# A change to a kernel

A Trainium2 kernel in raw Bass. Each change is traced through the code before it is run; then its result is given, and at the end why.

## The inputs

From the reference program:

~~~python
D_MODEL = 1024
BATCH = 1
SEQ = 1024
DEPTH = 2
DEC_BATCH = 8
DEC_SEQ = 1
PAST_LEN = 4096
PAGE_SIZE = 128
N_META = 16
N_A_LAYERS = DEPTH // 2
N_B_LAYERS = DEPTH - N_A_LAYERS
POOL_WINDOWS = (2, 4, 8, 16)
N_POOL_GROUPS = len(POOL_WINDOWS)
POOL_GROUP = D_MODEL // N_POOL_GROUPS
POOL_HIST = max(POOL_WINDOWS) - 1
N_HEADS = 8
QK_NOPE = 128
QK_ROPE = 64
V_HEAD = 128
Q_LORA = 384
KV_LORA = 256
ROPE_THETA = 10000.0
D_FF = -(-8 * D_MODEL // (3 * 256)) * 256
ALPHA = (2 * DEPTH) ** 0.25
BETA = (8 * DEPTH) ** -0.25
Q_BLOCK = 128
LN_EPS = 1e-5
RMS_EPS = 1e-6
SM_SCALE = (QK_NOPE + QK_ROPE) ** -0.5
kernel_name = "yoco_pool_mla_decoder_step"
_drawn_inputs = setup_inputs
def setup_inputs(seed: int = 0) -> dict:
    key = jax.random.key(seed)
    ks = jax.random.split(key, 24)
    n_pages = PAST_LEN // PAGE_SIZE
    n_used = DEC_BATCH * n_pages
    n_pool_pages = n_used + n_used // 4
    def nrm(k, shape, scale):
        return jax.random.normal(k, shape, jnp.float32) * scale
    page_table = jax.random.permutation(ks[5], n_pool_pages)[:n_used].reshape(DEC_BATCH, n_pages).astype(jnp.int32)
    return {
        'x_prompt': nrm(ks[0], (BATCH, SEQ, D_MODEL), 1.0),
        'x_sample': nrm(ks[1], (DEC_BATCH, DEC_SEQ, D_MODEL), 1.0),
        'state_pool': nrm(ks[2], (N_A_LAYERS, DEC_BATCH, POOL_HIST, D_MODEL), 1.0),
        'cache_ckv': nrm(ks[3], (n_pool_pages, PAGE_SIZE, KV_LORA), 1.0),
        'cache_kpe': nrm(ks[4], (n_pool_pages, PAGE_SIZE, QK_ROPE), 1.0),
        'page_table': page_table,
        'meta_tokens': nrm(ks[6], (N_META, D_MODEL), 1.0),
        'ln_g': 1.0 + nrm(ks[7], (DEPTH, 2, D_MODEL), 0.01),
        'ln_b': nrm(ks[8], (DEPTH, 2, D_MODEL), 0.01),
        'pool_w': nrm(ks[9], (N_A_LAYERS, N_POOL_GROUPS, POOL_GROUP, POOL_GROUP), POOL_GROUP ** -0.5 * BETA),
        'pool_scale': 1.0 + nrm(ks[10], (N_A_LAYERS, D_MODEL), 0.1),
        'w_gate': nrm(ks[11], (DEPTH, D_MODEL, D_FF), D_MODEL ** -0.5),
        'w_up': nrm(ks[12], (DEPTH, D_MODEL, D_FF), D_MODEL ** -0.5),
        'w_down': nrm(ks[13], (DEPTH, D_FF, D_MODEL), D_FF ** -0.5 * BETA),
        'wq_a': nrm(ks[14], (N_B_LAYERS, D_MODEL, Q_LORA), D_MODEL ** -0.5),
        'q_norm': 1.0 + nrm(ks[15], (N_B_LAYERS, Q_LORA), 0.01),
        'wq_b': nrm(ks[16], (N_B_LAYERS, Q_LORA, N_HEADS * (QK_NOPE + QK_ROPE)), Q_LORA ** -0.5),
        'wo': nrm(ks[17], (N_B_LAYERS, N_HEADS * V_HEAD, D_MODEL), (N_HEADS * V_HEAD) ** -0.5 * BETA),
        'wkv_a': nrm(ks[18], (D_MODEL, KV_LORA + QK_ROPE), D_MODEL ** -0.5),
        'kv_norm': 1.0 + nrm(ks[19], (KV_LORA,), 0.01),
        'wkv_b': nrm(ks[20], (KV_LORA, N_HEADS, QK_NOPE + V_HEAD), KV_LORA ** -0.5),
    }
def setup_inputs(seed=0):
    import zlib
    import numpy as np
    out = dict(_drawn_inputs(seed))
    spreads = {}
    factors = {'cache_ckv': 5.899,
     'cache_kpe': 8.0,
     'ln_g': 2.744,
     'ln_b': 2.685,
     'q_norm': 8.0,
     'kv_norm': 5.781}
    for name, (base, spread) in spreads.items():
        noise = np.random.default_rng([zlib.crc32(name.encode()), seed]).standard_normal(out[name].shape)
        drawn = base * np.exp(spread * noise) if base else spread * noise
        out[name] = __import__('jax').numpy.asarray(drawn.astype(out[name].dtype))
    for name, factor in factors.items():
        out[name] = (out[name] * factor).astype(out[name].dtype)
    return out
~~~

## The kernel

This version passes the check below. Parts that the changes do not touch are left out, as marked.

~~~python
from contextlib import ExitStack
import numpy as np
import concourse.bass as bass
from concourse import mybir
from concourse.alu_op_type import AluOpType as ALU
F32 = mybir.dt.float32
F32R = mybir.dt.float32r
I32 = mybir.dt.int32
ACT = mybir.ActivationFunctionType
AX = mybir.AxisListType
P = 128
BANK = 512
# ... lines 13 to 36 left out
def kept_constants(n_heads, n_samples, past, half, scale):
# ... lines 38 to 44 left out
    rows = np.arange(64)
# ... lines 46 to 99 left out
class Sems:
    STAGES = ("mix", "ffn0", "att", "ffn1")
    def __init__(self, ctx, nc, tiles, steps):
        self.ctx, self.nc, self.made = ctx, nc, {}
        rows = tiles + 1
        every = {n: rows for n in ("stats", "root", "scale", "normed", "gained", "rows")}
        every.update({n: 2 * tiles + 1 for n in ("turned", "turned_hi", "turned_lo")})
        every.update(gain_in=32, norm_steps=7 * rows + 2, unit_done=2 * rows, unit_taken=2 * rows)
# ... lines 108 to 114 left out
    def shared(self, name):
        stage, _, rest = name.partition("_")
        if stage not in self.STAGES:
            return name, 0
        before = self.STAGES[:self.STAGES.index(stage)]
        return rest, sum(self.totals[b].get(rest, 0) for b in before)
    def __getitem__(self, name):
        name, _ = self.shared(name)
# ... lines 123 to 127 left out
class Chain:
    def __init__(self, eng, sem, base=0):
        self.eng, self.sem, self.base, self.n = eng, sem, base, 0
    def link(self, ins):
        ins.then_inc(self.sem, 1)
        self.n += 1
        self.eng.wait_ge(self.sem, self.base + self.n)
def wait_apart(eng, k):
    eng.sem_inc(k.s["apart"], 1)
def hi_part(act, hi, src, scale=1.0):
    return act.activation(hi, src, ACT.Copy, scale=scale)
def lo_part(dve, lo, src, hi, scale=None):
    if scale is None:
        return dve.tensor_tensor(lo, src, hi.bitcast(F32), ALU.subtract)
    return dve.scalar_tensor_tensor(out=lo, in0=src, scalar=scale, in1=hi.bitcast(F32),
                                    op0=ALU.mult, op1=ALU.subtract)
# ... lines 144 to 172 left out
def dve_add_unit(dve, k, ph, u, t, e, nt, scaled, chain):
# ... lines 174 to 176 left out
    ps = k.ps[:, unit_bank(2 * t + e), :]
    def add(part):
        if scaled:
            return dve.scalar_tensor_tensor(out=row, in0=row, scalar=ALPHA, in1=part, op0=ALU.mult, op1=ALU.add)
        return dve.tensor_tensor(row, row, part, ALU.add)
    if t < k.tiles:
        add(ps).then_inc(s[ph + "_unit_taken"], 1)
        return
    chain.link(add(ps[0:nt]))
    dve.tensor_tensor(row, row, ps[LO:LO + nt], ALU.add).then_inc(s[ph + "_unit_taken"], 1)
# ... lines 187 to 208 left out
def dve_row_scale(dve, k, ph, t, nt, chain):
# ... lines 210 to 214 left out
    dve.tensor_scalar(k.shift[0:n, col], k.mean_var[0:n, t, 0:1], k.scale[0:n, col], -1.0,
                      ALU.mult, ALU.mult).then_inc(k.s[ph + "_scale"], 1)
# ... lines 217 to 222 left out
def pool_gain_bias(pool, k, ph, t, nt):
# ... lines 224 to 228 left out
    pool.tensor_tensor(row, row, k.gain[0:n, :], ALU.mult).then_inc(k.s[ph + "_gained"], 1)
    pool.wait_ge(*k.s.at(ph + "_gained", t + 1))
    pool.tensor_tensor(row, row, k.bias[0:n, :], ALU.add).then_inc(k.s[ph + "_rows"], 1)
# ... lines 232 to 264 left out
        src = k.ps[:, turn_bank(k, t, 0), 0:k.kc * nt].rearrange("p (j n) -> p j n", j=k.kc)
# ... lines 266 to 270 left out
def act_turned_hi(act, k, ph, t, nt):
    for n, src, hi, _ in turned_parts(k, ph, t, nt):
        act.wait_ge(*k.s.at(ph + "_turned", n + 1))
        hi_part(act, hi, src).then_inc(k.s[ph + "_turned_hi"], 1)
def dve_turned_lo(dve, k, ph, t, nt):
    for n, src, hi, lo in turned_parts(k, ph, t, nt):
        dve.wait_ge(*k.s.at(ph + "_turned_hi", n + 1))
        lo_part(dve, lo, src, hi).then_inc(k.s[ph + "_turned_lo"], 1)
# ... lines 279 to 411 left out
        src = k.ps[:, POOLED_BANKS[half], :].rearrange("p (j n) -> p j n", j=4)
        return (src, k.pooled_hi[:, t % 2, 4 * half:4 * half + 4, :], k.pooled_lo[:, t % 2, 4 * half:4 * half + 4, :])
    src = k.ps[:, POOLED_BANKS[half], 0:4 * nt].rearrange("p (j n) -> p j n", j=4)
    return (src, k.pooled_tail[:, 4 * half:4 * half + 4, 0:nt], k.pooled_tail[:, 4 * half:4 * half + 4, LO:LO + nt])
def mixer_act(act, k):
    s = k.s
    def pooled(t):
        for half in range(2):
# ... lines 420 to 422 left out
            src, hi, _ = pooled_parts(k, t, half)
            hi_part(act, hi, src).then_inc(s["pooled_hi"], 1)
    pooled(0)
    for n in range(2):
        act.wait_ge(s["pool_fold_steps"], 2)
        hi_part(act, k.pool_hi[:, 4 * n:4 * n + 4, :], k.pool_raw[:, 4 * n:4 * n + 4, :]).then_inc(s["pool_w_hi"], 1)
# ... lines 429 to 434 left out
def mixer_dve(dve, k):
    s = k.s
    def pooled(t):
        for half in range(2):
            dve.wait_ge(s["pooled_hi"], 2 * t + half + 1)
            src, hi, lo = pooled_parts(k, t, half)
            lo_part(dve, lo, src, hi).then_inc(s["pooled_lo"], 1)
# ... lines 442 to 445 left out
    for n in range(2):
        dve.wait_ge(s["pool_w_hi"], n + 1)
        lo_part(dve, k.pool_lo[:, 4 * n:4 * n + 4, :], k.pool_raw[:, 4 * n:4 * n + 4, :],
# ... lines 449 to 461 left out
class Ffn:
# ... lines 463 to 467 left out
    def name(self, name):
        return self.ph + "_" + name
    def s(self, name):
        return self.k.s[self.name(name)]
    def part(self, p):
        width = -(-(self.k.seq + self.nt) // (2 * PARTS)) * 2
        return p * width, min((p + 1) * width, self.k.seq + self.nt)
    def pieces(self, p):
        a, b = self.part(p)
# ... lines 477 to 479 left out
    def h_view(self, par, part, slot, piece):
        where, a, b, at = piece
        if where == 0:
            return self.k.h[:, par, part, slot, at:at + b - a]
        return self.k.h_tail[:, par, slot, part * LO:part * LO + b - a]
# ... lines 485 to 497 left out
    def wgu(self, st, c_slot, m, part):
        if self.layer == 1 and isinstance(st, int) and st == 0 and c_slot == 0:
            return self.k.wgu_first[:, m, part]
        return self.k.wgu[:, c_slot, m, part]
    def split_first(self, eng, act):
        for m in range(2):
            hi, lo = (self.wgu(0, 0, m, q).rearrange("p c n -> p (c n)") for q in range(2))
            self.split_tile(eng, 0, m, hi, lo, act)
    def sp(self, sp):
# ... lines 507 to 522 left out
        def body(st, par):
# ... lines 524 to 529 left out
            for n, (kind, c) in enumerate(plan):
# ... lines 531 to 543 left out
    def split_tile(self, eng, st, i, hi, lo, act):
        if act:
            eng.wait_ge(*self.k.s.at(self.name("raw_in%d" % (i % 3)), 16 * (2 * st + i // 3 + 1)))
            hi_part(eng, hi, self.raw(i)).then_inc(self.s("w_hi"), 1)
        else:
            eng.wait_ge(*self.k.s.at(self.name("w_hi"), 6 * st + i + 1))
            lo_part(eng, lo, self.raw(i), hi).then_inc(self.s("w_lo"), 1)
    def split_gate_up(self, eng, st, i, c, slot, act):
        if act and not (isinstance(c, int) and c < 2):
            eng.wait_ge(*self.k.s.at(self.name("gu_done"), PARTS * c - PARTS))
        for m in range(2):
            hi, lo = (self.k.wgu[:, slot, m, q].rearrange("p c n -> p (c n)") for q in range(2))
            self.split_tile(eng, st, i + m, hi, lo, act)
# ... lines 557 to 582 left out
    def gate_up(self, pe, st, slot, p):
        k, ps = self.k, self.k.ps
# ... lines 585 to 593 left out
        a, b = self.part(p)
# ... lines 595 to 602 left out
    def pe(self, pe):
        k, nt, ps = self.k, self.nt, self.k.ps
        def down(group, par, t):
# ... lines 606 to 608 left out
            for e in range(2):
# ... lines 610 to 613 left out
                for c in range(2):
                    w = (k.wd[:, 0, c, cols], k.wd[:, 1, c, cols])
                    if t < k.tiles:
                        rows = slice(t * P, (t + 1) * P)
                        mm = product(pe, out, (k.h[:, par, 0, c, rows], k.h[:, par, 1, c, rows]), w, c == 0, c == 1)
# ... lines 619 to 621 left out
        def down_last(t):
# ... lines 623 to 625 left out
            p = next(p for p in range(PARTS) if min((t + 1) * P, k.seq) <= self.part(p)[1])
            pe.wait_ge(*self.k.s.at(self.name("h_lo"), 2 * (PARTS + 1) * st + self.h_count(PARTS + (p if t < k.tiles else 2))))
            for e in range(2):
# ... lines 629 to 632 left out
                for n in range(4):
# ... lines 634 to 636 left out
                    if t < k.tiles:
                        rows = slice(t * P, (t + 1) * P)
                        mm = product(pe, out, (k.h[:, par, 0, c, rows], k.h[:, par, 1, c, rows]), w, n == 0, n == 3)
# ... lines 640 to 653 left out
    def act(self, act):
        k, nt = self.k, self.nt
        def silu(st, slot, p):
            g = PARTS * slot + p
            n = 2 * PARTS * st + g
            a, b = self.part(p)
# ... lines 660 to 663 left out
        def hidden_hi(st, slot, p, par):
# ... lines 665 to 668 left out
            for piece in self.pieces(p):
                hi_part(act, self.h_view(par, 0, slot, piece), k.hidden[:, g % 2, piece[1]:piece[2]])\
# ... lines 671 to 687 left out
    def dve(self, dve):
        k, nt = self.k, self.nt
        def mul(st, slot, p):
            g = PARTS * slot + p
            n = 2 * PARTS * st + g
            a, b = self.part(p)
# ... lines 694 to 696 left out
            dve.tensor_tensor(k.hidden[:, g % 2, 0:b - a], k.silu[:, g % 2, 0:b - a], k.ps[:, 2 * (g % 2) + 1, 0:b - a],
                              ALU.mult).then_inc(self.s("h_mul"), 1)
        def hidden_lo(st, slot, p, par):
            g = PARTS * slot + p
            dve.wait_ge(*self.k.s.at(self.name("h_hi"), 2 * (PARTS + 1) * st + self.h_count(g)))
            for piece in self.pieces(p):
                lo_part(dve, self.h_view(par, 1, slot, piece), k.hidden[:, g % 2, piece[1]:piece[2]],
# ... lines 704 to 732 left out
    for slot in range(3):
# ... lines 734 to 770 left out
def latent_split(eng, k, n, act):
    s = k.s
    hi, lo = k.lat_w(n)
    if act:
# ... lines 775 to 781 left out
        hi_part(eng, hi, k.lat_raw(n)).then_inc(s["lat_w_hi"], 1)
    else:
        eng.wait_ge(s["lat_w_hi"], n + 1)
        lo_part(eng, lo, k.lat_raw(n), hi).then_inc(s["lat_w_lo"], 1)
def latent_unit(pe, k, u):
# ... lines 787 to 796 left out
    bank = unit_bank(u)
    for kc in range(k.kc):
        hi, lo = k.lat_w(4 * (u // half) + kc // 2)
        wt = (hi[:, kc % 2, :], lo[:, kc % 2, :])
        if t < k.tiles:
            rows = slice(t * P, (t + 1) * P)
            mm = product(pe, k.ps[:, bank, 0:w], (k.xt_hi[:, kc, rows], k.xt_lo[:, kc, rows]), wt,
                         kc == 0, kc == k.kc - 1)
        else:
            mm = product_tail(pe, k.ps[0:LO + nt, bank, 0:w], k.xt_tail[:, kc, 0:LO + nt], wt,
                              kc == 0, kc == k.kc - 1)
    mm.then_inc(s["lat_unit_done"], 1)
def latent_pe(pe, k):
    s, nt = k.s, k.ns + k.nm
    half = k.tiles + 1
    def turn(u):
# ... lines 813 to 817 left out
        for b in range(LAT_BLOCKS):
            mm = pe.transpose(k.ps[:, u % 4, b * n:(b + 1) * n], k.lat_row[0:n, u % 3, b * P:(b + 1) * P],
                              k.ident[0:n, 0:n])
# ... lines 821 to 830 left out
    ps = k.ps[:, u % 4, 0:LAT_BLOCKS * n].rearrange("p (b n) -> p b n", b=LAT_BLOCKS)
# ... lines 832 to 836 left out
def latent_act(act, k):
    s, nt, half = k.s, k.ns + k.nm, k.tiles + 1
    for step in range(latent_tasks(k) + 3):
# ... lines 840 to 842 left out
        if u < latent_tasks(k):
# ... lines 844 to 846 left out
            if u >= 3:
                act.wait_ge(s["lat_turned"], u - 2)
                if u - 3 < half:
                    before = sum(4 if t == k.tiles else 2 for t in range(u - 2) if t % 3 == u % 3)
                    act.wait_ge(s["lat_out%d" % (u % 3)], 16 * before)
# ... lines 852 to 858 left out
        if step >= 3:
            v = step - 3
            act.wait_ge(s["lat_turned"], v + 1)
            src, hi, lo, sample = latent_parts(k, v)
            if v == 0:
                act.wait_ge(s["lat_pads"], 2)
            hi_part(act, hi, src).then_inc(s["lat_hi"], 1)
def latent_dve(dve, k):
    s, nt, half = k.s, k.ns + k.nm, k.tiles + 1
    chain = Chain(dve, s["lat_steps"])
    def take(u):
        t, w = u % half, latent_width(k, u)
        dve.wait_ge(s["lat_unit_done"], u + 1)
        ps = k.ps[:, unit_bank(u), 0:w]
# ... lines 873 to 876 left out
        else:
            chain.link(dve.tensor_copy(k.lat_in[0:nt, u % 2, 0:w], ps[LO:LO + nt]))
            dve.tensor_tensor(k.lat_in[0:nt, u % 2, 0:w], k.lat_in[0:nt, u % 2, 0:w], ps[0:nt], ALU.add)\
               .then_inc(s["lat_unit_taken"], 1)
    def finish(u):
# ... lines 882 to 890 left out
        chain.link(dve.tensor_scalar(k.lat_var[0:n, col], k.lat_ss[0:n, col], 1.0 / rms, RMS_EPS, ALU.mult, ALU.add))
        newton_rsqrt(dve, k.lat_scale[0:n, col], k.lat_root[0:n, col], k.lat_var[0:n, col], k.lat_newton[0:n, col], chain)
        ins = dve.scalar_tensor_tensor(out=out[:, 0:rms], in0=x[:, 0:rms], scalar=k.lat_scale[0:n, col],
                                       in1=gain[0:n, 0:rms], op0=ALU.mult, op1=ALU.mult)
# ... lines 895 to 899 left out
        ins = dve.tensor_tensor(out[:, r:r + 2 * h], x[:, r:r + 2 * h], table[:, 0:2 * h], ALU.mult)
        dve.tensor_tensor(k.rope_tmp[0:n, 0:h], x[:, r + h:r + 2 * h], table[:, 2 * h:3 * h], ALU.mult)
        chain.link(dve.tensor_tensor(k.rope_tmp[0:n, h:2 * h], x[:, r:r + h], table[:, 3 * h:4 * h], ALU.mult))
        chain.link(dve.tensor_tensor(out[:, r:r + 2 * h], out[:, r:r + 2 * h], k.rope_tmp[0:n, 0:2 * h], ALU.add))
        dve.tensor_copy(out[:, r + 2 * h:r + 4 * h], out[:, r:r + 2 * h]).then_inc(s["lat_ready"], 1)
    def lo(u):
        dve.wait_ge(s["lat_hi"], u + 1)
        src, hi, lo, sample = latent_parts(k, u)
        if sample is not None:
            dve.tensor_copy(sample[1], sample[0])
        lo_part(dve, lo, src, hi).then_inc(s["lat_lo"], 1)
    for step in range(latent_tasks(k) + 4):
# ... lines 912 to 919 left out
        if step >= 4:
            lo(step - 4)
def latent_pool(pool, k):
    pool.wait_ge(*k.s.at("ffn0_unit_done", 18 * k.ffn[0].groups))
    end = k.nm + k.seq
    for part in range(2):
        pool.memset(k.lat[:, part, 0:LAT_BLOCKS, end:k.keys].bitcast(F32), 0.0).then_inc(k.s["lat_pads"], 1)
# ... lines 927 to 935 left out
def units_at(k, h, n, place):
# ... lines 937 to 942 left out
    if h % 2 == 0:
        return [(kind, h // 2 + 1 if kind == "qp" else h + 1, t, bank) for kind, t, bank in FOR_ODD.get((n, place), [])
                if kind != "qp" or h + 2 < k.heads]
    return [(kind, (h + 1) // 2 if kind == "v" else h + 1, t, bank) for kind, t, bank in FOR_EVEN.get((n, place), [])]
def unit_numbers(k):
# ... lines 948 to 951 left out
    return {u: i for i, u in enumerate(order)}
# ... lines 953 to 965 left out
def runs_of(fill):
    runs = []
    for place, (b, slot) in enumerate(fill):
        if runs and runs[-1][1] + runs[-1][2] == slot:
            runs[-1][2] += 1
        else:
            runs.append([place, slot, 1])
# ... lines 973 to 975 left out
for _n in range(64):
    for _f in fills_of(_n % 8):
        RUNS_BEFORE.append(RUNS_BEFORE[-1] + len(runs_of(_f)))
# ... lines 979 to 1017 left out
def split_own(eng, k, h, act):
    s = k.s
    for n, (raw, parts) in enumerate(((k.wn_raw(h), k.wn), (k.wk_raw(h), k.wk))):
        if act:
# ... lines 1022 to 1026 left out
            hi_part(eng, parts[:, 0], raw).then_inc(s["own_w_hi"], 1)
        else:
            eng.wait_ge(s["own_w_hi"], 2 * h + n + 1)
            lo_part(eng, parts[:, 1], raw, parts[:, 0]).then_inc(s["own_w_lo"], 1)
def split_rotary(eng, k, j, act):
    s = k.s
    if act:
# ... lines 1034 to 1036 left out
        hi_part(eng, k.wr[:, 0], k.wr_raw(j)).then_inc(s["wr_hi"], 1)
    else:
        eng.wait_ge(s["wr_hi"], j + 1)
        lo_part(eng, k.wr[:, 1], k.wr_raw(j), k.wr[:, 0]).then_inc(s["wr_lo"], 1)
def split_values(eng, k, j, act):
    s = k.s
    if act:
# ... lines 1044 to 1046 left out
        hi_part(eng, k.wv[:, 0], k.wv_raw).then_inc(s["wv_hi"], 1)
    else:
        eng.wait_ge(s["wv_hi"], j + 1)
        lo_part(eng, k.wv[:, 1], k.wv_raw, k.wv[:, 0]).then_inc(s["wv_lo"], 1)
# ... lines 1051 to 1057 left out
def unit_out(k, kind, h, t, bank):
    if kind == "qn":
        cols = slice(t * BANK, (t + 1) * BANK)
        return k.ps[:, bank, :], k.qn[:, h % 2, 0, cols], k.qn[:, h % 2, 1, cols]
    w = k.keys // 3
    cols = slice(t * w, (t + 1) * w)
    return k.ps[:, bank, 0:w], k.kn[:, h % 2, 0, cols], k.kn[:, h % 2, 1, cols]
def values_parts(k, j, t, bank):
    out = k.ps[:, bank, :].rearrange("p (b h e) -> p b h e", b=2, h=2)
# ... lines 1067 to 1074 left out
def heads_pe(pe, k):
# ... lines 1076 to 1078 left out
    def unit(kind, h, t, bank):
        out = k.ps[:, bank, :]
# ... lines 1081 to 1097 left out
        else:
            pe.wait_ge(s["wv_lo"], h + 1)
            for n, b in enumerate((2 * t + 1, 2 * t + 2) if t < 4 else (0,)):
# ... lines 1101 to 1108 left out
    def placed_units(h, n, place):
        for u in units_at(k, h, n, place):
            kind, owner, t, bank = u
# ... lines 1112 to 1137 left out
    def sample_queries(j):
# ... lines 1139 to 1147 left out
        for h in range(2):
            for c in range(2):
                mm = pe.transpose(k.ps[:, 2, (2 * h + c) * P:(2 * h + c + 1) * P], k.wk_raw(2 * j + h)[:, c, :], k.ident)
# ... lines 1151 to 1160 left out
    def new_scores():
        pe.wait_ge(s["sq_taken"], 6 * (k.heads // 2))
        for b in range(k.ns):
            for m in range(3):
                rows = slice(0, 64 if m == 2 else P)
                mm = pe.matmul(k.ps[0:1, 2, 8 * b:8 * b + 8], k.lat_s[rows, m, b:b + 1], k.q_all[rows, :, m, b],
# ... lines 1167 to 1207 left out
    def turn(m, f):
# ... lines 1209 to 1219 left out
        for place, (b, slot) in enumerate(fills[f]):
            c0 = 0 if b == 0 else k.nm + (b - 1) * P
            mm = pe.transpose(k.ps[:, 5 + g % 2, place * P:(place + 1) * P], k.probs[:, m % 2, c0:c0 + P], k.ident)
        mm.then_inc(s["filled"], 1)
    def values(g):
# ... lines 1225 to 1240 left out
        for n, (b, slot) in enumerate(slots):
# ... lines 1242 to 1251 left out
    for m in range(8 * k.heads + 3):
# ... lines 1253 to 1256 left out
        if n % 2 == 0 and m >= 4:
            values((m - 4) // 2)
# ... lines 1259 to 1272 left out
def heads_act(act, k):
    s = k.s
    def unit(u):
        kind, h, t, bank = u
        act.wait_ge(s["hd_unit_done"], k.unit_no[u[:3]] + 1)
        if kind == "qp":
            if h:
                act.wait_ge(s["qp_steps"], 4 * (h - 1) + 2 * t + 2)
            for a in range(4):
                b = a ^ 1
                act.activation(k.swapped[t][32 * a:32 * a + 32, :], k.ps[32 * b:32 * b + 32, bank, :], ACT.Copy)\
                   .then_inc(s["swapped"], 1)
            return
        if kind == "v":
            for src, hi, _ in values_parts(k, h, t, bank):
                hi_part(act, hi, src).then_inc(s["v_hi"], 1)
            return
        src, hi, _ = unit_out(k, kind, h, t, bank)
        hi_part(act, hi, src, k.sm_scale if kind == "qn" else 1.0).then_inc(s["hd_unit_hi"], 1)
    def rotary_query(h):
# ... lines 1293 to 1295 left out
        for t in range(2):
            cols = slice(t * BANK, (t + 1) * BANK)
            rows = slice(64 * half, 64 * half + 64)
            act.wait_ge(s["qp_steps"], 4 * (h // 2) + 2 * t + 2)
            hi_part(act, k.qp[rows, half, cols], k.rotated[rows, t, :]).then_inc(s["qp_hi"], 1)
# ... lines 1301 to 1317 left out
    def turned(m, f):
# ... lines 1319 to 1325 left out
        for place, slot, count in runs_of(fills[f]):
            src, hi, _ = turned_view(k, g, m, place, slot, count)
            hi_part(act, hi, src).then_inc(s["pt_hi"], 1)
# ... lines 1329 to 1370 left out
    src = k.ps[:, 5 + g % 2, place * P:(place + count) * P].rearrange("p (b n) -> p b n", b=count)
    return src, k.pt[:, 0, slot:slot + count, cols], k.pt[:, 1, slot:slot + count, cols]
def heads_dve(dve, k):
    s = k.s
    def unit(u):
        kind, h, t, bank = u
        number = k.unit_no[u[:3]]
        if kind == "qp":
# ... lines 1379 to 1384 left out
            dve.tensor_tensor(rotated, k.ps[:, bank, :], k.rope_cols[:, 0, cols], ALU.mult).then_inc(s["hd_unit_lo"], 1)
            dve.tensor_tensor(k.swapped[t], k.swapped[t], k.rope_cols[:, 1, cols], ALU.mult).then_inc(s["qp_steps"], 1)
            dve.wait_ge(s["hd_unit_lo"], number + 1)
            dve.wait_ge(s["qp_steps"], 4 * h + 2 * t + 1)
            dve.tensor_tensor(rotated, rotated, k.swapped[t], ALU.add).then_inc(s["qp_steps"], 1)
            return
        if kind == "v":
            before = value_ops_before(k, h, t)
            parts = list(values_parts(k, h, t, bank))
            dve.wait_ge(s["v_hi"], before + len(parts))
            for n, (src, hi, lo) in enumerate(parts):
                lo_part(dve, lo, src, hi).then_inc(s["v_lo"], 1)
            dve.wait_ge(s["v_lo"], before + len(parts))
            dve.sem_inc(s["hd_unit_lo"], 1)
            return
        src, hi, lo = unit_out(k, kind, h, t, bank)
        dve.wait_ge(s["hd_unit_hi"], operands_before(number))
        lo_part(dve, lo, src, hi, k.sm_scale if kind == "qn" else None).then_inc(s["hd_unit_lo"], 1)
    def operands_before(number):
        return sum(v <= number for u, v in k.unit_no.items() if u[0] in ("qn", "kn"))
    def rotary_query(h):
        half = h % 2
        rows, others = slice(64 * half, 64 * half + 64), slice(64 - 64 * half, 128 - 64 * half)
        for t in range(2):
            cols = slice(t * BANK, (t + 1) * BANK)
            dve.wait_ge(s["qp_hi"], 2 * h + t + 1)
            lo_part(dve, k.qp[others, half, cols], k.rotated[rows, t, :], k.qp[rows, half, cols]).then_inc(s["qp_lo"], 1)
    def sample_queries(j):
        dve.wait_ge(s["sq_copied"], 5 * j + 4)
        src = k.ps[:, 7, 256:272].rearrange("p (h b) -> p h b", h=2)
        dve.tensor_scalar(k.sq_nope, src, k.sm_scale, None, ALU.mult).then_inc(s["sq_taken"], 1)
        o = KEPT.at["rope_sample"][0]
        cos, sin = k.kept[:, o:o + 1], k.kept[:, o + 1:o + 2]
        dve.tensor_scalar(k.sq_swapped, k.sq_swapped, sin, k.sm_scale, ALU.mult, ALU.mult).then_inc(s["sq_steps"], 1)
        dve.tensor_scalar(k.sq_rotated, k.ps[:, 7, 272:280], cos, k.sm_scale, ALU.mult, ALU.mult).then_inc(s["sq_steps"], 1)
        dve.wait_ge(s["sq_steps"], 3 * j + 2)
        dve.tensor_tensor(k.sq_rotated, k.sq_rotated, k.sq_swapped, ALU.add).then_inc(s["sq_steps"], 1)
# ... lines 1422 to 1428 left out
    def row_max(m):
# ... lines 1430 to 1436 left out
        dve.tensor_tensor(last, last, k.kept[:, o:o + masked], ALU.add).then_inc(s["masked"], 1)
# ... lines 1438 to 1440 left out
    def normalise(m):
# ... lines 1442 to 1446 left out
        dve.tensor_scalar(p, p, k.row_inv[:, m % 2:m % 2 + 1], None, ALU.mult).then_inc(s["p_ready"], 1)
    def turned(m, f):
# ... lines 1449 to 1453 left out
        for place, slot, count in runs_of(fills[f]):
            src, hi, lo = turned_view(k, g, m, place, slot, count)
            lo_part(dve, lo, src, hi).then_inc(s["pt_lo"], 1)
# ... lines 1457 to 1494 left out
def heads_pool(pool, k):
    pool.wait_ge(k.s["lat_unit_done"], latent_tasks(k))
    for part in range(2):
        pool.memset(k.pt[:, part, EXTRA_SLOT, 0:P].bitcast(F32), 0.0).then_inc(k.s["extra_zero"], 1)
        for slot in range(3):
            pool.memset(k.v[:, part, slot, 0, :].bitcast(F32), 0.0).then_inc(k.s["extra_zero"], 1)
    split_rotary(pool, k, 0, False)
    split_own(pool, k, 0, False)
    split_values(pool, k, 0, False)
    split_rotary(pool, k, 1, False)
    split_own(pool, k, 1, False)
    for h in range(k.heads):
        for n in range(8):
# ... lines 1508 to 1515 stand in the diff
    dve.wait_ge(k.s["kept_in"], 16)
    for q in range(4):
        rows = slice(32 * q, 32 * q + 32)
        dve.tensor_scalar(k.block[rows, :], k.pages[rows, q::4], float(32), k.kept[rows, o:o + 1], ALU.mult, ALU.add)\
           .then_inc(k.s["block_ready"], 1)
def decode_steps(step):
    for b in range(8):
        for c in range(CHUNKS):
            step(b, b % 2, c, True, b > 0 or c >= 1, b > 1 or (b == 1 and c >= LAG))
    for c in range(CHUNKS):
        step(8, 0, c, False, c == 0, True)
    for c in range(LAG + 2):
        step(9, 1, c, False, False, c < LAG)
def softmax_of(b):
    return 1 <= b <= 8
def split_outputs(k, eng, b, c, act):
    if b < 8:
        return
    h = c - LAG if b == 8 else c + CHUNKS - LAG
    if not 0 <= h < k.heads:
        return
    if act:
        if h == 0:
            eng.wait_ge(k.s["dpv_done"], 7 * CHUNKS)
        hi_part(eng, k.xt_hi[:, h, 0:k.seq], k.ot[:, h, :]).then_inc(k.s["o_hi"], 1)
    else:
        eng.wait_ge(k.s["o_hi"], h + 1)
        if h == k.heads - 1:
            eng.wait_ge(k.s["dpv_done"], 7 * CHUNKS + 1)
        lo_part(eng, k.xt_lo[:, h, 0:k.seq], k.ot[:, h, :], k.xt_hi[:, h, 0:k.seq]).then_inc(k.s["o_lo"], 1)
def output_of(b):
    return 2 <= b <= 9
def decode_sp(sp, k):
    s = k.s
    for slot in range(3):
# ... lines 1551 to 1555 left out
    for b in range(1, 8):
        sp.wait_ge(s["late_taken"], 2 * b)
        sp.dma_start(k.ckv_new, k.ckv_sample[b:b + 1, 0, :]).then_inc(s["new_in"], 16)
    sp.wait_ge(s["dc_lo"], k.ns * CHUNKS)
    for r in range(2):
        sp.dma_start(k.value_w[:, r], k.wkv_b[r * P:(r + 1) * P, :, P:2 * P]).then_inc(s["value_w_in"], 16)
def decode_pool(pool, k):
# ... lines 1563 to 1571 left out
        for src, dst in ((ckv, k.cache_raw(u % 4)[:, 0:1024]), (kpe, k.cache_raw(u % 4)[:, 1024:1280])):
# ... lines 1573 to 1575 left out
    pool.wait_ge(s["own_w_lo"], 2 * k.heads)
    pool.wait_ge(s["wr_lo"], k.heads // 2)
    pool.wait_ge(s["wv_lo"], k.heads // 2)
    pool.wait_ge(s["sq_done"], k.heads)
    pool.wait_ge(s["sq_taken"], 6 * (k.heads // 2))
    for u in range(2):
        load(u)
    pool.wait_ge(s["hd_unit_done"], len(k.unit_no))
    pool.wait_ge(s["qp_lo"], 2 * k.heads)
    pool.memset(k.band_q.bitcast(F32), 0.0).then_inc(s["band_zero"], 1)
    pool.memset(k.max_col, 0.0).then_inc(s["band_zero"], 1)
    pool.memset(k.xt_tail.bitcast(F32), 0.0).then_inc(s["band_zero"], 1)
# ... lines 1588 to 1596 stand in the diff
    return vb, vc, CHUNKS * vb + vc
def decode_pe(pe, k):
    s = k.s
    def turn_keys(b, c):
        u = CHUNKS * b + c
# ... lines 1602 to 1611 stand in the diff
            mm.then_inc(s["kt_turned"], 1)
    def scores(b, c):
        u = CHUNKS * b + c
        if c == 0:
            pe.wait_ge(s["band_lo"], b + 1)
            if b:
                pe.wait_ge(s["ds_taken"], b)
        win = slice(BAND_HI - 8 * c, BAND_HI - 8 * c + P)
# ... lines 1620 to 1626 stand in the diff
            else:
                for par in range(2):
                    part = out.rearrange("p (m a n) -> p m a n", m=2, a=2)[:, :, par, :]
                    for x in (hi, lo):
                        mm = pe.matmul(part, k.band_q[:, 2 + par, win], x.rearrange("p (m n) -> p m n", m=2),
                                       start=False, stop=c == CHUNKS - 1 and par == 1 and x is lo)
            mm.then_inc(s["kt_used"], 1)
    def values(b, par, c):
        vb, vc, v = before_value(b, c)
# ... lines 1636 to 1646 stand in the diff
        return 1 + 3 * b + n
    def max_row(b):
        pe.wait_ge(s["row_max"], b + 1)
        if b:
            pe.wait_ge(s["late_taken"], 2 * b)
        pe.matmul(k.ps[:, SMALL_BANK, 0:64], k.max_col, k.ident[0:64, 0:64], start=True, stop=True)\
          .then_inc(s["small"], 1)
    def max_spread(b):
        pe.wait_ge(s["max_tiled"], b + 1)
        wait_apart(pe, k)
        pe.matmul(k.ps[0:64, SMALL_BANK, 64:65], k.max_tile, k.one[0:1], start=True, stop=True).then_inc(s["small"], 1)
    def turn_probs(b):
        pe.wait_ge(s["dexp"], b + 1)
        if b:
# ... lines 1661 to 1667 stand in the diff
        pe.wait_ge(s["neg_taken"], b + 1)
        if output_of_late(b):
            pe.wait_ge(s["out_taken"], b)
        pe.wait_ge(s["new_in"], 16 * (b + 1))
        wait_apart(pe, k)
        o = KEPT.at["same_head"][0]
        pe.matmul(k.ps[0:8, SMALL_BANK, 65:66], k.kept[0:64, o:o + 8], k.exp_sum, start=True, stop=False)
        pe.matmul(k.ps[0:8, SMALL_BANK, 65:66], k.new_p, k.one[0:1], start=False, stop=True)
        pe.matmul(k.ps[0:8, SMALL_BANK, 256:512], k.new_p, k.ckv_new, start=True, stop=True)\
          .then_inc(s["small"], 1)
    def output_of_late(b):
        return b >= 1
    def turn_output(b):
        pe.wait_ge(s["out_norm"], b + 1)
        wait_apart(pe, k)
        for r in range(2):
            mm = pe.transpose(k.ps[:, SMALL_BANK, 80 + 8 * r:88 + 8 * r], k.out_rows[:, r * P:(r + 1) * P], k.ident[0:8, 0:8])
# ... lines 1685 to 1689 left out
    def step(b, par, c, keys, sc, va):
# ... lines 1691 to 1694 left out
        if sc:
            if c == 0:
                scores(b - 1, CHUNKS - 1)
# ... lines 1698 to 1701 left out
        if va:
            values(b, par, c)
        if c == 1 and softmax_of(b):
            max_spread(b - 1)
        if c == 4 and output_of(b):
# ... lines 1707 to 1710 left out
    pe.wait_ge(s["out_taken"], k.ns)
    pe.wait_ge(s["value_w_in"], 32)
    for h in range(k.heads):
        for r in range(2):
            mm = pe.matmul(k.ps[:, TAIL_BANK, 8 * h:8 * h + 8], k.value_w[:, r, h, :], k.out_lat[:, :, r, h],
                           start=r == 0, stop=r == 1)
    mm.then_inc(s["tail_out"], 1)
def decode_act(act, k):
    s = k.s
    def step(b, par, c, keys, sc, va):
        def key_hi(m):
            u = CHUNKS * b + c
# ... lines 1723 to 1729 stand in the diff
        if c == 2 and softmax_of(b):
# ... lines 1731 to 1737 stand in the diff
            key_hi(2)
        if c == 0 and keys:
            if b:
                act.wait_ge(s["kt_used"], 3 * CHUNKS * b)
            hi_part(act, k.band_q[:, :, BAND_HI:BAND_HI + 8], k.q_of(b)).then_inc(s["band_hi"], 1)
        if c == 0 and softmax_of(b):
            act.wait_ge(s["kt_used"], 3 * CHUNKS * b)
            act.activation(k.scores_s, k.ps[0:64, SCORE_BANK, :], ACT.Copy).then_inc(s["ds_steps"], 1)
        if c == 1 and softmax_of(b):
            act.wait_ge(s["neg_taken"], b)
            if b >= 2:
                act.wait_ge(s["late_taken"], 2 * (b - 1))
            act.activation(k.probs_s, k.scores_s, ACT.Exp, bias=k.neg_m, scale=1.0, accum_out=k.exp_sum)\
# ... lines 1751 to 1754 left out
        if keys:
            v = CHUNKS * b + c
            if v >= 2 * CHUNKS:
                act.wait_ge(s["dpv_done"], v - 2 * CHUNKS + 1)
            act.wait_ge(s["cache_in%d" % (c % 4)], 32 * (2 * b + c // 4 + 1))
            hi_part(act, k.values[:, par, c, :, 0:256], k.cache_raw(c % 4)[:, 0:1024].rearrange("p (i e) -> p i e", i=4))\
                .then_inc(s["dc_hi"], 1)
        split_outputs(k, act, b, c, True)
    act.wait_ge(s["o_copied"], 4 * k.heads)
    act.wait_ge(s["band_zero"], 3)
    act.wait_ge(s["sq_taken"], 6 * (k.heads // 2))
    decode_steps(step)
def decode_dve(dve, k):
    s = k.s
# ... lines 1769 to 1791 stand in the diff
            dve.wait_ge(s["small"], 1 + 3 * (b - 1) + 1)
            dve.tensor_reduce(k.max_head, k.ps[0:1, SMALL_BANK, 0:64].rearrange("p (c h) -> p h c", c=CHUNKS), AX.X,
                              ALU.max).then_inc(s["dmax_steps"], 1)
            dve.wait_ge(s["dmax_steps"], b)
            tile = k.max_tile.rearrange("p (c h) -> p c h", c=CHUNKS)
            dve.tensor_tensor(tile, k.max_head.unsqueeze(1).to_broadcast([1, CHUNKS, 8]),
                              k.new_s[:, bass.ts(b - 1, 8)].unsqueeze(1).to_broadcast([1, CHUNKS, 8]), ALU.max)\
# ... lines 1799 to 1809 stand in the diff
                .then_inc(s["band_lo"], 1)
        if c == 0 and softmax_of(b):
            dve.wait_ge(s["ds_steps"], b)
            dve.tensor_tensor(k.scores_s, k.scores_s, k.ps[64:128, SCORE_BANK, :], ALU.add).then_inc(s["ds_taken"], 1)
            dve.wait_ge(s["ds_taken"], b)
            dve.tensor_reduce(k.max_col[:, 0:1], k.scores_s, AX.X, ALU.max).then_inc(s["row_max"], 1)
        if c == 1 and softmax_of(b):
            dve.wait_ge(s["small"], 1 + 3 * (b - 1) + 2)
            dve.tensor_scalar(k.neg_m, k.ps[0:64, SMALL_BANK, 64:65], -1.0, None, ALU.mult).then_inc(s["neg_taken"], 1)
            if b > 1:
                dve.wait_ge(s["new_p"], b - 1)
            dve.wait_ge(s["max_tiled"], b)
            dve.tensor_tensor(k.new_diff, k.new_s[:, bass.ts(b - 1, 8)], k.max_tile[:, 0:8], ALU.subtract)\
               .then_inc(s["new_d"], 1)
        if c == 4 and output_of(b):
            dve.wait_ge(s["out_turned"], b - 1)
            dve.tensor_copy(k.out_of(b - 2), k.ps[:, SMALL_BANK, 80:96]).then_inc(s["out_taken"], 1)
        if c == 4 and softmax_of(b):
            dve.wait_ge(s["small"], 1 + 3 * (b - 1) + 3)
            dve.reciprocal(k.sum_inv, k.ps[0:8, SMALL_BANK, 65:66]).then_inc(s["late_taken"], 1)
            dve.tensor_copy(k.new_out, k.ps[0:8, SMALL_BANK, 256:512]).then_inc(s["late_taken"], 1)
        if keys:
            dve.wait_ge(s["dc_hi"], CHUNKS * b + c + 1)
            lo_part(dve, k.values[:, par, c, :, 256:512], k.cache_raw(c % 4)[:, 0:1024].rearrange("p (i e) -> p i e", i=4),
                    k.values[:, par, c, :, 0:256]).then_inc(s["dc_lo"], 1)
        split_outputs(k, dve, b, c, False)
    decode_steps(step)
def samples_operand(dve, k):
    s = k.s
    dve.wait_ge(s["tail_out"], 1)
    src = k.ps[:, TAIL_BANK, 0:64].rearrange("p (h b) -> p h b", h=k.heads)
    dve.tensor_copy(k.xt_tail[:, :, 0:k.ns], src).then_inc(s["o_tail"], 1)
    dve.wait_ge(s["o_tail"], 1)
    lo_part(dve, k.xt_tail[:, :, LO:LO + k.ns], src, k.xt_tail[:, :, 0:k.ns]).then_inc(s["o_tail"], 1)
def project_sp(sp, k):
    s = k.s
    sp.wait_ge(s["dc_lo"], k.ns * CHUNKS)
# ... lines 1847 to 1856 left out
def project_split(eng, k, act):
    s = k.s
    for c in range(k.heads):
        if act:
            eng.wait_ge(s["wo_in%d" % (c % 3)], 16 * (c // 3 + 1))
            hi_part(eng, k.wo[:, 0, c, :], k.raw[:, c % 3, :]).then_inc(s["wo_hi"], 1)
        else:
            eng.wait_ge(s["wo_hi"], c + 1)
            lo_part(eng, k.wo[:, 1, c, :], k.raw[:, c % 3, :], k.wo[:, 0, c, :]).then_inc(s["wo_lo"], 1)
def project_pe(pe, k):
    s, ns = k.s, k.ns
    def units(t):
        for e in range(2):
# ... lines 1870 to 1876 left out
            for c in range(k.heads):
# ... lines 1878 to 1880 left out
                if t < k.tiles:
                    rows = slice(t * P, (t + 1) * P)
                    mm = product(pe, out, (k.xt_hi[:, c, rows], k.xt_lo[:, c, rows]), w, c == 0, c == k.heads - 1)
# ... lines 1884 to 1887 left out
def project_act(act, k):
    act.wait_ge(k.s["dpv_done"], k.ns * CHUNKS)
# ... lines 1890 to 1900 left out
def trunk(nc, k):
# ... lines 1902 to 1912 left out
    with ExitStack() as ctx:
# ... lines 1914 to 1919 left out
        k.ps = ctx.enter_context(nc.psum_tensor("ps", [P, 8, BANK], F32))
# ... lines 1921 to 1958 left out
        LAT_W = [(XT + at, XT + at + 2 * (k.kv_w if n < 4 else k.q_w)) for n, at in
                 enumerate((4096, 5376, 10976, 12512, 0, 1536, 3072, 4096))]
# ... lines 1961 to 2007 left out
        k.values, k.key_t, k.band_q, k.prob_t = take(2, CHUNKS, 4, 512), take(2, 1280), take(4, BAND), take(4, P)
# ... lines 2009 to 2015 left out
        k.new_out, k.out_rows = take_plain(256)[0:8], take_plain(256)[0:8]
# ... lines 2017 to 2021 left out
        k.neg_m, k.exp_sum, k.sum_inv = take_plain(1)[0:64], take_plain(1)[0:64], take_plain(1)[0:8]
        assert at[0] <= GB + 2048
        k.scores_s, k.probs_s = cut(plain, M1, BANK)[0:64], cut(plain, M1 + BANK, BANK)[0:64]
# ... lines 2025 to 2027 left out
        k.block, k.block_now = sb("block", [P, 8 * CHUNKS], I32)[:, :], sb("block_now", [P, 4], I32)[:, :]
        k.pages = cut(plain, k.m3, 256).bitcast(I32)
        k.ident = k.kept[:, KEPT.at["ident"][0]:KEPT.at["ident"][0] + P]
# ... lines 2031 to 2038 left out
        def _(sp):
# ... lines 2040 to 2050 left out
        def _(pe):
# ... lines 2052 to 2059 left out
        def _(act):
# ... lines 2061 to 2070 left out
        def _(dve):
# ... lines 2072 to 2080 left out
        def _(pool):
# ... lines 2082 to 2127 left out
~~~

## The check

Each version is built for the chip and then run in the instruction-level simulator with its race detector on. The run must end, and the outputs must be finite and agree with the reference within bounds. A version can fail by a data race, a semaphore race, a deadlock, NaN or inf, wrong values, a read of memory that it has not written, or a refusal by the build. The simulator fills memory that was never written with NaN and refuses most reads of bytes that still belong to an earlier tile.

## Change 1, to the kernel above

~~~diff
--- before.py
+++ after.py
@@ -1508,8 +1508,8 @@
             split_times(pool, k, h, n, False)
 CHUNKS, LAG = 8, 3
 BAND, BAND_HI, BAND_LO = 184, 56, 120
-KEY_BANKS = (0, 1, 2, 7)
-SCORE_BANK, VALUE_BANK, SMALL_BANK, PROB_BANK, TAIL_BANK = 3, 4, 5, 6, 7
+SCORE_BANK, SMALL_BANK, ROPE_BANK, TAIL_BANK = 3, 5, 7, 7
+VALUE_BANKS = (4, 6)
 def page_index_dve(dve, k):
     o = KEPT.at["row_in_block"][0]
     dve.wait_ge(k.s["pages_in"], 16)
@@ -1588,9 +1588,11 @@
     pool.wait_ge(s["filled"], FILLS_BEFORE[8 * k.heads])
     for u in range(2, k.ns * CHUNKS):
         load(u)
-def key_part(k, u_c, m):
+def prob_rows(k):
+    return k.ps[:, ROPE_BANK, 256:512]
+def key_part(k, b, c, m):
     w = 256 if m == 2 else 512
-    bank = KEY_BANKS[(3 * u_c + m) % 4]
+    bank = ROPE_BANK if m == 2 else (2 * (CHUNKS * b + c) + m) % 3
     return k.ps[:, bank, 0:w], k.key_t[:, 0, m * 512:m * 512 + w], k.key_t[:, 1, m * 512:m * 512 + w]
 def before_value(b, c):
     vb, vc = (b - 1, c - LAG) if c >= LAG else (b - 2, c + CHUNKS - LAG)
@@ -1602,10 +1604,10 @@
         raw = k.cache_raw(c % 4)
         pe.wait_ge(s["cache_in%d" % (c % 4)], 32 * (2 * b + c // 4 + 1))
         for m in range(3):
-            q = 3 * u + m
-            if q >= 4:
-                pe.wait_ge(s["kt_lo"], q - 3)
-            ps = key_part(k, c, m)[0]
+            before = (3 * u - 4, 3 * u - 2, 3 * u)[m]
+            if before > 0:
+                pe.wait_ge(s["kt_lo"], before)
+            ps = key_part(k, b, c, m)[0]
             for i in range(2 if m == 2 else 4):
                 src = raw[:, 1024 + i * P:1024 + (i + 1) * P] if m == 2 else raw[:, i * 256 + m * P:i * 256 + (m + 1) * P]
                 mm = pe.transpose(ps[:, i * P:(i + 1) * P], src, k.ident)
@@ -1620,7 +1622,7 @@
         out = k.ps[:, SCORE_BANK, :]
         for m in range(3):
             pe.wait_ge(s["kt_lo"], 3 * u + m + 1)
-            _, hi, lo = key_part(k, c, m)
+            _, hi, lo = key_part(k, b, c, m)
             if m < 2:
                 pe.matmul(out, k.band_q[:, m, win], hi, start=c == 0 and m == 0, stop=False)
                 mm = pe.matmul(out, k.band_q[:, m, win], lo, start=False, stop=False)
@@ -1636,11 +1638,11 @@
         slot = vb % 2
         if vc == 0:
             pe.wait_ge(s["dpt_lo"], vb + 1)
-            if vb:
-                pe.wait_ge(s["do_steps"], 4 * vb)
+            if vb >= 2:
+                pe.wait_ge(s["do_steps"], 4 * (vb - 1))
         pe.wait_ge(s["dc_lo"], v + 1)
         for i in range(4):
-            mm = pe.matmul(k.ps[0:72, VALUE_BANK, :], k.prob_t[:, i, 8 * vc:8 * vc + 72], k.values[:, slot, vc, i, :],
+            mm = pe.matmul(k.ps[0:72, VALUE_BANKS[vb % 2], :], k.prob_t[:, i, 8 * vc:8 * vc + 72], k.values[:, slot, vc, i, :],
                            start=vc == 0 and i == 0, stop=vc == CHUNKS - 1 and i == 3)
         mm.then_inc(s["dpv_done"], 1)
     def small(b, n):
@@ -1661,7 +1663,7 @@
             pe.wait_ge(s["dpt_lo"], b)
         wait_apart(pe, k)
         for i in range(4):
-            mm = pe.transpose(k.ps[:, PROB_BANK, i * 64:(i + 1) * 64], k.probs_s[:, i * P:(i + 1) * P], k.ident[0:64, 0:64])
+            mm = pe.transpose(prob_rows(k)[:, i * 64:(i + 1) * 64], k.probs_s[:, i * P:(i + 1) * P], k.ident[0:64, 0:64])
         mm.then_inc(s["dp_turned"], 1)
     def late(b):
         pe.wait_ge(s["new_p"], b + 1)
@@ -1723,7 +1725,7 @@
             act.wait_ge(s["kt_turned"], 3 * u + m + 1)
             if u >= 1:
                 act.wait_ge(s["kt_used"], 3 * (u - 1) + m + 1)
-            src, hi, _ = key_part(k, c, m)
+            src, hi, _ = key_part(k, b, c, m)
             hi_part(act, hi, src).then_inc(s["kt_hi"], 1)
         if keys:
             key_hi(0)
@@ -1731,7 +1733,7 @@
             act.wait_ge(s["dp_turned"], b)
             if b >= 2:
                 act.wait_ge(s["dpv_done"], CHUNKS * (b - 1))
-            hi_part(act, k.prob_t[:, :, 0:64], k.ps[:, PROB_BANK, 0:256].rearrange("p (i n) -> p i n", i=4))\
+            hi_part(act, k.prob_t[:, :, 0:64], prob_rows(k).rearrange("p (i n) -> p i n", i=4))\
                 .then_inc(s["dpt_hi"], 1)
         if keys:
             key_hi(1)
@@ -1769,23 +1771,8 @@
     def step(b, par, c, keys, sc, va):
         def key_lo(m):
             dve.wait_ge(s["kt_hi"], 3 * (CHUNKS * b + c) + m + 1)
-            src, hi, lo = key_part(k, c, m)
+            src, hi, lo = key_part(k, b, c, m)
             lo_part(dve, lo, src, hi).then_inc(s["kt_lo"], 1)
-        if c == LAG and output_of(b):
-            dve.wait_ge(s["dpv_done"], CHUNKS * (b - 1))
-            ps = k.ps[:, VALUE_BANK, :]
-            dve.wait_ge(s["late_taken"], 2 * (b - 1))
-            base = 4 * (b - 2)
-            rows = k.out_rows
-            def add(part, n):
-                dve.wait_ge(s["do_steps"], base + n)
-                return dve.tensor_tensor(rows, rows, part, ALU.add)
-            dve.tensor_tensor(rows, k.new_out, ps[0:8, 0:256], ALU.add).then_inc(s["do_steps"], 1)
-            add(ps[0:8, 256:512], 1).then_inc(s["do_steps"], 1)
-            add(ps[64:72, 0:256], 2).then_inc(s["do_steps"], 1)
-            add(ps[64:72, 256:512], 3).then_inc(s["do_steps"], 1)
-            dve.wait_ge(s["do_steps"], base + 4)
-            dve.tensor_scalar(rows, rows, k.sum_inv, None, ALU.mult).then_inc(s["out_norm"], 1)
         if keys:
             key_lo(0)
         if c == 1 and softmax_of(b):
@@ -1799,11 +1786,26 @@
                .then_inc(s["max_tiled"], 1)
         if c == 2 and softmax_of(b):
             dve.wait_ge(s["dpt_hi"], b)
-            lo_part(dve, k.prob_t[:, :, 64:128], k.ps[:, PROB_BANK, 0:256].rearrange("p (i n) -> p i n", i=4),
+            lo_part(dve, k.prob_t[:, :, 64:128], prob_rows(k).rearrange("p (i n) -> p i n", i=4),
                     k.prob_t[:, :, 0:64]).then_inc(s["dpt_lo"], 1)
         if keys:
             key_lo(1)
             key_lo(2)
+        if c == LAG and output_of(b):
+            dve.wait_ge(s["dpv_done"], CHUNKS * (b - 1))
+            ps = k.ps[:, VALUE_BANKS[b % 2], :]
+            dve.wait_ge(s["late_taken"], 2 * (b - 1))
+            base = 4 * (b - 2)
+            rows = k.out_rows
+            def add(part, n):
+                dve.wait_ge(s["do_steps"], base + n)
+                return dve.tensor_tensor(rows, rows, part, ALU.add)
+            dve.tensor_tensor(rows, k.new_out, ps[0:8, 0:256], ALU.add).then_inc(s["do_steps"], 1)
+            add(ps[0:8, 256:512], 1).then_inc(s["do_steps"], 1)
+            add(ps[64:72, 0:256], 2).then_inc(s["do_steps"], 1)
+            add(ps[64:72, 256:512], 3).then_inc(s["do_steps"], 1)
+            dve.wait_ge(s["do_steps"], base + 4)
+            dve.tensor_scalar(rows, rows, k.sum_inv, None, ALU.mult).then_inc(s["out_norm"], 1)
         if c == 0 and keys:
             dve.wait_ge(s["band_hi"], b + 1)
             lo_part(dve, k.band_q[:, :, BAND_LO:BAND_LO + 8], k.q_of(b), k.band_q[:, :, BAND_HI:BAND_HI + 8])\
~~~

### Trace

1. Hunks in order.
 - Constants: `KEY_BANKS`, `VALUE_BANK` and `PROB_BANK` go. `ROPE_BANK` = 7 and `VALUE_BANKS` = (4, 6) come in. `TAIL_BANK` stays 7.
 - `prob_rows` is bank 7, columns 256:512. `key_part` takes b. Parts m<2 use bank (2u+m)%3, and m=2 uses bank 7, columns 0:256.
 - `turn_keys`: `kt_lo` thresholds become 3u-4, 3u-2 and 3u.
 - `scores`: call signature only.
 - `values`: bank `VALUE_BANKS[vb % 2]`, with the wait `do_steps` >= 4(vb-1) from vb=2.
 - `turn_probs`, ACT and DVE: `prob_rows`, and `key_part` with b.
 - DVE: the output block for c == LAG moves behind `key_lo(1)` and `key_lo(2)`, and its bank is `VALUE_BANKS[b % 2]`.

2. Key banks 0 to 2. Let q' = 2u+m. The earlier user of a bank is q'-3.
 - For m=0 this is (u-2, m=1), whose lo is `kt_lo` number 3(u-2)+2 = 3u-4. It matches.
 - For m=1 it is (u-1, m=0), number 3u-2. It matches.
 - First trips: u=0 uses banks 0, 1 and 7 with no wait. At u=1, m=0 goes to unused bank 2 (-1, no wait) and m=1 goes to bank 0 after `kt_lo` 1. At u=2, m=0 goes to bank 1 after 2, and m=1 to bank 2 after 4, which is (1,0).
 - Last trip: u=63, m=0 waits for 185, the lo of (61,1).
 - `kt_lo` follows `kt_hi` for each part, so the ACT read is covered as well.

3. Rope part: u, m=2 waits for `kt_lo` >= 3u, which is the lo of (u-1, m=2). Bank 7 is therefore free of key readers when it is rewritten.

4. First use of bank 7. Previously it was written at u=1, m=0 behind `cache_in1`. Now it is written at u=0, m=2 behind `cache_in0`. Pool issues both loads in `for u in range(2): load(u)` after the same waits, including `sq_taken` and `sq_done`. The body of `load` and any starting wait of PE are left out. On the printed lines the protection is equal, and nothing printed on PE lay between the two uses except the wait for `cache_in1`.

5. Value banks.
 - PE writes vb into bank vb%2. `output_of(b)` reads vb = b-2 from b%2, the same parity.
 - Finishing vb' brings `do_steps` to 4(vb'+1). The bank's former user is vb-2, so 4(vb-1) is needed and is what is waited for. vb=2 waits for 4 (vb 0 taken), and vb=7 waits for 24 (vb 5 taken).
 - At b=9 the read is `VALUE_BANKS[1]` = 6, and vb=7 wrote 6.
 - Bank 6 formerly held probabilities from step (1,2). Its first value write is now at (2,3), which is later.

6. Does the moved output block deadlock?
 - DVE at (b,3) does key_lo 0 to 2 first. These need `kt_turned` from `turn_keys(b,3)`, which waits at most for 3u, the DVE work of (b,2).
 - The block then waits for `dpv_done` 8(b-1). Its last member is values(b-2, 7) at PE step (b,2), and `before_value` gives c+5 = 7 there.
 - values(b-1, 0) at (b,3) needs 4(b-2), reached by the block of step b-1. No cycle forms.
 - `new_out` and `sum_inv` are rewritten only at c == 4, behind the block on DVE. `out_rows` was read by `turn_output` of the previous batch, ahead of `out_taken`, which DVE waited for at (b-1,4) through `out_turned`.

7. Bank 7, PE write of the probabilities against key readers. `turn_probs(b-1)` waits for `dexp` >= b. The exp at ACT (b,1) follows ACT's `key_hi(2)` of that chunk and waits for `neg_taken` >= b. DVE does `neg_m` after `key_lo(2)` of chunk 1. ScalarE and VectorE queues are strict FIFO, so both readers of chunk 1 precede the write.

8. Does a key write fall onto ACT's read of the probabilities? The lines of `step` in PE that place `turn_probs` (1691 to 1694) are left out. With keys turned first, `dp_turned` follows the rope write of chunk 2. The next rope write, chunk 3, waits for `kt_lo` 3u, i.e. `key_lo(2)` of chunk 2, which DVE issues after the probability lo. That closes both readers. With the opposite order it would be open. ACT's order, `key_hi(0)` before the wait for `dp_turned`, fits keys first, but this is not printed proof.

9. ACT against DVE on bank 7 at (b,2). DVE's probability lo waits for `dpt_hi`. After incrementing it, ACT goes on to `key_hi(1)` (512 columns in another bank) and `key_hi(2)` (bank 7, columns 0:256). `key_hi(2)` waits for `kt_turned` and `kt_used` 3(u-1)+3. The latter comes from scores(b,1), which needs `kt_lo` of chunk 1 and not `dpt_lo`. So DVE's read of columns 256:512 and ACT's read of columns 0:256 are unordered. The bytes are disjoint and both are reads. The Trainium skill's PSUM page says that two engines reading one bank and quadrant at the same time do collide on the chip. Values cannot change through ordering alone, and the large `key_hi(1)` usually separates the two. A checker that counts unordered reads in one bank would report it; one that needs a write would not.

10. Other ACT/DVE pairs in bank 7. ACT's probability hi against DVE's chunk 1 lo is ordered by `neg_taken`. ACT's `key_hi(2)` of chunk 3 needs PE's rope write, which is behind `kt_lo`. Closed.

11. Tail: the `TAIL_BANK` write waits for `out_taken` 8, issued by DVE after every probability and key read. Batch 8 has no keys, so its probabilities meet no rope traffic.

12. Accumulation and legality: fp32 transposes into 256 + 256 columns fill one 2 KiB bank. They accumulate nothing, so clearing bits in bank 7 harms no group. Value groups open with `start` at vc=0, i=0, each in its own bank. No new operand kinds appear.

13. Weighing: thresholds, parity and progress all hold. The riskiest new access is the probabilities beside the rope keys in bank 7. PE writes there are closed by `kt_lo` >= 3u and the `neg_taken` chain, given keys-first order. What remains open is the unordered read pair of step 9. A pass is somewhat more likely; if it fails, a PSUM bank conflict is the expected form.

Verdict before the run: it passes the check (chance of passing: 60 in 100).

### Result

The version failed with a data race.

~~~text
PsumBankConflict: PSUM bank conflict (core 0): DVE READ(ps) and the earlier Activation READ(ps) both use PSUM bank 7, partitions 0-31, and nothing orders them: the earlier instruction is Activation instruction #825 and engine DVE is only synchronized with Activation instructions through #823.
Prior Instruction I-13198 : ACT Activation wait:S[kt_used]>=30 out=[dt.float32r@split_set+33792:[[37952, 128], [1, 256]]] in=[dt.float32@ps_set+3584:[[4096, 128], [1, 256]], 0, 1, 0] func=ActivationFunctionType.Copy  update:S[kt_hi]++1
Current Instruction I-16997 : DVE TensorTensor wait:S[dpt_hi]>=1 out=[dt.float32r@split_set+36128:[[37952, 128], [128, 4], [1, 64]]] in=[dt.float32@ps_set+3840:[[4096, 128], [1, 256]], dt.float32@split_set+36064:[[37952, 128], [128, 4], [1, 64]]] op=AluOpType.subtract  update:S[dpt_lo]++1
~~~

## Trying a fix

Step 9 found it. ACT's `kt_used` >= 30 is `key_hi(2)` at u=10, that is (1,2), reading bank 7 from column 0; DVE's `dpt_hi` >= 1 is the probability lo, from column 256. That `key_hi(2)` must wait for `dpt_lo` >= b.

~~~diff
--- before.py
+++ after.py
@@ -1727,4 +1727,6 @@
                 act.wait_ge(s["kt_used"], 3 * (u - 1) + m + 1)
             src, hi, _ = key_part(k, b, c, m)
+            if m == 2 and c == 2 and softmax_of(b):
+                act.wait_ge(s["dpt_lo"], b)
             hi_part(act, hi, src).then_inc(s["kt_hi"], 1)
         if keys:
~~~

The wait puts ACT's rope read after DVE's probability read, once per batch. DVE reaches that read after `key_lo(0)` and `dpt_hi`, both supplied by ACT ahead of the wait, so no cycle forms. The count is right: batch b-1 makes `dpt_lo` equal b. The remaining risk is a later conflict the first one hid, such as the left-out placement of `turn_probs` or the first value write in bank 6; both look ordered. Chance of passing: 84 in 100.

The patched version passed the check.

The run confirms that ordering `key_hi(2)` behind `dpt_lo` removes the conflict and that no other fault shows in the check; the patched version was not run on a chip. The patch cures the fault and gives up the overlap of those two reads. "once per batch" is seven waits: at b=8 there are no keys. That `turn_probs` looks ordered was a guess at left-out lines.

## Why change 1 failed

The deciding rule is from the Trainium skill's PSUM page: two engines in one bank and quadrant must be ordered, two reads included, even at disjoint columns. Before the change the probabilities had `PROB_BANK` 6, apart from the `KEY_BANKS`, so the same unordered pair of reads was harmless. A chip can be harmed where they overlap: error 1004 and mostly wrong data in the colliding reads. That overlap was not run here.

The trace in hindsight. Step 9 found the exact pair, and the verdict still went to a pass. Step 9 itself said "Values cannot change through ordering alone", though the PSUM page it cited says that colliding readers mostly get wrong data, even at disjoint columns. It also leaned on "the large `key_hi(1)` usually separates the two". That is a guess about duration, not an order: DVE may start its read late, and in the failing version none of the waits ahead of ACT's `key_hi(2)` depended on that read.

It then left open whether the checker needs a write, although the PSUM rule names reads against reads.

Recounted, the thresholds of steps 2 and 3, the parity of step 5 and the progress argument of step 6 hold. The keys-first order that step 8 could only assume still rests on left-out lines; the patched version's pass agrees with it.

To carry over. When a change puts two PSUM views in one bank, list every pair of accesses by different engines on the same quadrant, reads against reads at disjoint columns included. Require a semaphore chain for each pair, not a likely gap in time.
